# A change to a kernel

A Trainium2 kernel in raw Bass. Each change is traced through the code before it is run; then its result is given, and at the end why.

## The inputs

From the reference program:

~~~python
D_MODEL = 1024
BATCH = 1
SEQ = 256
DEPTH = 2
HEAD_DIM = 64
LRU_WIDTH = D_MODEL // 2
LRU_BLOCKS = LRU_WIDTH // HEAD_DIM
SB_HEADS = D_MODEL // 256
FOX_HEADS = D_MODEL // 256
SB_WIDTH = SB_HEADS * HEAD_DIM
FOX_WIDTH = FOX_HEADS * HEAD_DIM
D_MIX = LRU_WIDTH + SB_WIDTH + FOX_WIDTH
CONV_WIDTH = 4
LRU_C = 8.0
D_FF = 2816
Q_BLOCK = 128
N_SUB = 3
EPS = 1e-6
SPLIT_SIZES = (LRU_WIDTH, LRU_WIDTH,
               SB_WIDTH, SB_WIDTH, SB_WIDTH,
               FOX_WIDTH, FOX_WIDTH, FOX_WIDTH,
               FOX_HEADS)
N_IN = sum(SPLIT_SIZES)
SPLIT_POINTS = tuple(int(v) for v in np.cumsum(SPLIT_SIZES)[:-1])
CHUNK = 64
NEG_INF = -1e30
N_MIXERS = 4
GROUP_W = D_MODEL // N_MIXERS
D_MIX_2 = N_MIXERS * GROUP_W
POOL_WINDOWS = (2, 4, 8, 16)
N_POOL_GROUPS = len(POOL_WINDOWS)
POOL_GROUP = GROUP_W // N_POOL_GROUPS
CA_HEADS = GROUP_W // HEAD_DIM
CA_LEFT_CHUNKS = 8
CA_MAX_REL = 256
CA_REL_SIZE = CHUNK + CA_MAX_REL
SA_HEADS = GROUP_W // HEAD_DIM
def setup_inputs(seed=0):
    out = dict(first_inputs(seed))
    for name, value in second_inputs(seed + 1).items():
        if name != "x":
            out[name + "_2"] = value
    return out
def setup_inputs(seed=0):
    import zlib
    import numpy as np
    out = dict(_drawn_inputs(seed))
    spreads = {}
    factors = {'b_rgate': 8.0,
     'b_igate': 8.0,
     'g_mix_2': 3.311,
     'pool_scale_2': 4.66,
     'ca_rel_2': 2.877,
     'mla_g_cq_2': 8.0,
     'mla_g_ckv_2': 7.61,
     'g_group_2': 4.321,
     'g_ffn_2': 4.576}
    for name, (base, spread) in spreads.items():
        noise = np.random.default_rng([zlib.crc32(name.encode()), seed]).standard_normal(out[name].shape)
        drawn = base * np.exp(spread * noise) if base else spread * noise
        out[name] = jnp.asarray(drawn.astype(out[name].dtype))
    for name, factor in factors.items():
        out[name] = (out[name] * factor).astype(out[name].dtype)
    return out
~~~

## The kernel

This version passes the check below. Parts that the changes do not touch are left out, as marked.

~~~python
from contextlib import ExitStack
import numpy as np
import concourse.bass as bass
from concourse import mybir
F32 = mybir.dt.float32
F32R = mybir.dt.float32r
ALU = mybir.AluOpType
ACT = mybir.ActivationFunctionType
AX = mybir.AxisListType
D = 1024
S = 256
KD = 8
# ... lines 13 to 28 left out
CONST_SPEC = [("bd", 128), ("ntri", 128), ("partner", 96), ("rev", 128), ("cos", 256), ("sin", 256),
              ("cnt", 512), ("causal", 128), ("nones", 128), ("chunk", 256), ("sbpos", 128), ("sb01", 128),
              ("ident", 128), ("ones", 128), ("eps", 1), ("one", 1)]
CONST, NCONST = columns(CONST_SPEC)
# ... lines 33 to 47 left out
FFN_AT = {n: j for j, n in enumerate(n for n in range(NSUB) if SUBS[n][0] == "ffn")}
# ... lines 49 to 54 left out
OUT0 = {1: 0, 4: 4, 6: 8, 8: 16}
# ... lines 56 to 62 left out
def build(nc, A):
    ctx = ExitStack()
    with ctx:
        def sb(name, shape, dtype=F32):
            return ctx.enter_context(nc.sbuf_tensor(name, shape, dtype))
        def sem(name):
            return ctx.enter_context(nc.semaphore(name))
        PS = ctx.enter_context(nc.psum_tensor("PS", [128, 8, 512], F32))
# ... lines 71 to 73 left out
        HL = sb("HL", [128, KD, 320], F32R)
        pad = sb("pad", [128, 16])
        WH = sb("WH", [128, NSPLIT, HALF], F32R)
# ... lines 77 to 87 stand in the diff
        SM_ = sb("SMALL", [128, 188])
        R = sb("R", [128, S])
        CB = sb("CB", [128, D])
        SCR_N = 22248
        scr_at = nc.sbuf_base
        SCR = sb("SCR", [128, SCR_N])
        AH = nc.alloc_sbuf_tensor_at("AH", [128, NF, S], F32R, offset=scr_at)
        AL = nc.alloc_sbuf_tensor_at("AL", [128, NF, S], F32R, offset=scr_at + 4 * NF * S)
        s_slot = [sem(f"s_slot{i}") for i in range(NSLOT)]
        s_const, s_const_rest, s_vec, s_xload = sem("s_const"), sem("s_const_rest"), sem("s_vec"), sem("s_xload")
        s_gates, s_mlaw, s_poolw = sem("s_gates"), sem("s_mlaw"), sem("s_poolw")
        s_toe_sa, s_toe_ca, s_out = sem("s_toe_sa"), sem("s_toe_ca"), sem("s_out")
        s_hi, s_lo, s_half = sem("s_hi"), sem("s_lo"), sem("s_half")
        s_cload, s_cb, s_mod, s_modh = (sem("s_" + k) for k in ("cload", "cb", "mod", "modh"))
        s_astep, s_dstep = sem("s_astep"), sem("s_dstep")
# ... lines 103 to 108 stand in the diff
        s_silu, s_glu, s_ah, s_al = sem("s_silu"), sem("s_glu"), sem("s_ah"), sem("s_al")
        s_op, s_x = sem("s_op"), sem("s_x")
        s_lam, s_lame, s_wfa, s_exact = sem("s_lam"), sem("s_lame"), sem("s_wfa"), sem("s_exact")
        s_prep, s_wfh, s_zero1, s_zero2 = sem("s_prep"), sem("s_wfh"), sem("s_zero1"), sem("s_zero2")
        s_proj = sem("s_proj")
        s_asc, s_amx, s_aex = sem("s_asc"), sem("s_amx"), sem("s_aex")
        s_atr, s_apt, s_apv = sem("s_atr"), sem("s_apt"), sem("s_apv")
        s_gnsq, s_gnss, s_gnr = sem("s_gnsq"), sem("s_gnss"), sem("s_gnr")
        s_gny, s_gnh, s_gnl = sem("s_gny"), sem("s_gnh"), sem("s_gnl")
        s_u, s_gate, s_gelusq, s_gelup, s_gelu, s_sig, s_lrut, s_lrue = (sem("s_" + k) for k in (
            "u", "gate", "gelusq", "gelup", "gelu", "sig", "lrut", "lrue"))
        s_om, s_mult, s_ylru = sem("s_om"), sem("s_mult"), sem("s_ylru")
        s_wf, s_fabs, s_fln, s_F = sem("s_wf"), sem("s_fabs"), sem("s_fln"), sem("s_F")
        s_fxsq, s_fxss, s_fxr, s_fox = sem("s_fxsq"), sem("s_fxss"), sem("s_fxr"), sem("s_fox")
        s_z, s_zl, s_zs, s_cum, s_ze, s_spv, s_fsel = (sem("s_" + k) for k in ("z", "zl", "zs", "cum", "ze", "spv", "fsel"))
        s_tk, s_relu, s_wsum, s_sel = sem("s_tk"), sem("s_relu"), sem("s_wsum"), sem("s_sel")
        s_savt, s_sav, s_krp, s_gcq, s_msq, s_mss, s_mr, s_rq, s_mn, s_rope, s_qkr = (sem("s_" + k) for k in (
            "savt", "sav", "krp", "gcq", "msq", "mss", "mr", "rq", "mn", "rope", "qkr"))
        s_mq, s_mk, s_mv, s_mkv, s_mlamask, s_zcak = (sem("s_" + k) for k in ("mq", "mk", "mv", "mkv", "mlamask", "zcak"))
        s_pmix, s_poolmm = sem("s_pmix"), sem("s_poolmm")
        s_o, s_oss, s_od, s_ot, s_oh, s_ol = (sem("s_" + k) for k in ("o", "oss", "od", "ot", "oh", "ol"))
        s_op2, s_xp = sem("s_op2"), sem("s_xp")
        def const(name, n=None, rows=128):
            n = n or dict(CONST_SPEC)[name]
            return CN[0:rows, CONST[name]:CONST[name] + n]
        def vec(name, i=0, n=1):
            return VC[:, VEC[name] + i:VEC[name] + i + n]
        ident, ones, bd, ntri, partner, rev, causal, nones = (const(n) for n in (
            "ident", "ones", "bd", "ntri", "partner", "rev", "causal", "nones"))
        eps = const("eps")
        ident1 = identr[:, :].bitcast(F32)
        one = const("one")
        chunk_of = (const("chunk")[:, 128:256], const("chunk")[:, 0:256])
        def v3(ap, a):
            return ap.rearrange("p (a s) -> p a s", a=a)
        def pair(b):
            return v3(PS[:, b, :], 2)
        units, UNIT0 = [], []
        for n, (kind, l, j) in enumerate(SUBS):
            UNIT0.append(len(units))
# ... lines 149 to 158 left out
        UNIT0.append(len(units))
        loads = [("ada", i, j) for i in (4, 5, 6, 7, 0, 2, 1, 3) for j in range(2)] + [("half", 0, 0), ("half", 1, 0)]
        for n, (kind, _, _) in enumerate(SUBS):
            for t in range(NTICK[kind]):
                for j in range(2):
                    h = 2 * (UNIT0[n] + t + 1) + j
                    if h < 2 * len(units):
                        loads.append(("half", h, 0))
                    if kind != "ffn":
                        loads += [("ada", *half_panel(n, q)) for q in range(2 * ADA_N[n]) if SHARE_AT[kind][q] == h - 2 * UNIT0[n]]
                if kind == "ffn":
                    loads += [("ada", i, j) for i, j in ada_halves(n, t)]
        place = {load: p for p, load in enumerate(loads)}
# ... lines 172 to 183 left out
        def scr(n):
            a = Scratch.at
            Scratch.at += n
            assert Scratch.at <= SCR_N, Scratch.at
            return SCR[:, a:a + n]
# ... lines 189 to 195 left out
        GT = v3(scr(1024), 4)
# ... lines 197 to 202 left out
        SBL = [v3(scr(768), 2) for _ in range(2)]
# ... lines 204 to 210 left out
        SBS = [v3(scr(768), 2) for _ in range(2)]
        FT = SQ[:, 0:2, :]
# ... lines 213 to 219 stand in the diff
        YL = nc.alloc_sbuf_tensor_at("YL", [128, KD, S], F32R, offset=scr_at + 4 * KD * S)
        P2_SM = [scr(1024) for _ in range(2)]
        PT2 = v3(scr(1024), 2)
        RL = [P2_SM[1], SQ[:, :, :].rearrange("p a s -> p (a s)")]
        MSQ = v3(P2_SM[0], 4)
# ... lines 225 to 234 left out
        WKR = [nc.alloc_sbuf_tensor_at(f"WKR{t}", [128, 128 * (t + 1)], F32R, offset=wk_at + 512 * t) for t in range(2)]
# ... lines 236 to 247 left out
        TCA, TSA = [[v3(scr(1024), 4), v3(scr(512), 4)] for _ in range(2)]
# ... lines 249 to 251 left out
        CAK = SQ[:, 0:4, :]
        OT = [SQ[:, 4 + i, :] for i in range(4)]
# ... lines 254 to 298 left out
        def turn_bank(n, o):
            o -= OUT0[n]
            return 6 + o % 2 if SUBS[n][0] == "mix1" else (7, 7, 7, 7, 7, 7, 4, 5)[o]
# ... lines 302 to 309 left out
        def _(e):
# ... lines 311 to 343 left out
            for g in range(2):
                for t, done in enumerate((s_fa, s_fd)):
# ... lines 346 to 350 left out
        def _(e):
            def toeplitz(dst, table, landed_sem):
                for c in range(4):
                    a, kt = 64 * (c % 2), c // 2
                    q0 = 64 * c - 128 * kt
                    src = bass.AP(tensor=table.tensor, offset=table.offset, ap=[[1, 64], [320, 4], [1, 256 - 64 * c]])
                    e.dma_start(dst[kt][a:a + 64, :, q0:], src).then_inc(landed_sem, 16)
            for buf in (FQ, FK, SBK, LX[:, :, 0:3]):
                e.memset(buf, 0.0).then_inc(s_zero1, 1)
            e.wait_ge(s_zero1, 2)
# ... lines 361 to 371 stand in the diff
                def step(ins):
                    nonlocal count
# ... lines 374 to 376 left out
                def ts(out, a, c1, c2, op0, op1=None):
                    return e.tensor_scalar(out, a, c1, c2, op0) if op1 is None else e.tensor_scalar(out, a, c1, c2, op0, op1)
# ... lines 379 to 382 left out
                step(ts(p_, q_, 1.0 / 15, 1.0 / 13, ALU.mult, ALU.add))
                for m in (11, 9, 7, 5, 3, 1):
                    step(e.tensor_tensor(p_, p_, q_, ALU.mult))
                    step(ts(p_, p_, 1.0 / m, None, ALU.add))
                step(e.tensor_tensor(p_, p_, s_, ALU.mult))
                step(ts(p_, p_, 2.0, None, ALU.mult))
                step(e.tensor_tensor(p_, p_, z, ALU.add))
                for l in range(2):
                    ts(spl[:, 8 * l:8 * l + 4], p_[:, 4 * l:4 * l + 4], 8.0, None, ALU.mult)
                    ts(spl[:, 8 * l + 4:8 * l + 8], p_[:, 4 * l:4 * l + 4], -8.0, None, ALU.mult)
                    last = ts(SM_[:, 156 + l:157 + l], vec(f"gqk{l}"), 0.125, None, ALU.mult)
                last.then_inc(s_prep, 1)
                for l in range(2):
                    e.wait_ge(s_wfa, l + 1)
                    e.tensor_tensor(WFL[:, l, :], vec(f"wf{l}", 0, 32), WFH[:, l, :].bitcast(F32), ALU.subtract).then_inc(s_wfh, 1)
            def remainders(n):
                j = FFN_AT[n]
                for f in range(NF):
                    e.wait_ge(s_ah, NF * j + f + 1)
                    e.tensor_tensor(AL[:, f, :], G6[:, 3 + f % 3, :], AH[:, f, :].bitcast(F32), ALU.subtract).then_inc(s_al, 1)
            softplus()
            for n, (kind, l, _) in enumerate(SUBS):
# ... lines 405 to 408 left out
                if kind == "mix1":
                    e.dma_start(SW1[:, :], A[f"gates{l}"]).then_inc(s_gates, 16)
                    e.wait_ge(s_lrut, l + 1)
                    e.tensor_tensor(GT, GT, LG, ALU.mult).then_inc(s_gelu, 1)
                if kind == "mix2":
# ... lines 414 to 416 left out
                    e.dma_start(PSR, bass.AP(tensor=row.tensor, offset=row.offset, ap=[[0, 128], [1, 256]])).then_inc(s_poolw, 16)
# ... lines 418 to 422 left out
                if n == 5:
# ... lines 424 to 428 left out
                    for i, buf in enumerate((QH, KH)):
# ... lines 430 to 434 left out
        def _(e):
            def mm(out, lhsT, rhs, start=True, stop=True, skip=False):
                return e.matmul(out, lhsT, rhs, start=start, stop=stop, skip_group_check=skip)
            def cols(i, n, out, first):
# ... lines 439 to 455 left out
                else:
# ... lines 457 to 459 left out
                    e.wait_ge(s_lo, i + 1)
                    for k in range(KD):
# ... lines 462 to 473 stand in the diff
                out = PS[:, b, 0:S + 2]
                if p == 0:
# ... lines 476 to 485 left out
                for k in range(last_chunk):
                    if p == 0:
# ... lines 488 to 498 stand in the diff
                    mm(out, wh[:, k, :], HL[:, k, 0:S + 2], start=False, stop=False)
                    last = mm(out, wl[:, k, :], HH[:, k, 0:S + 2], start=False, stop=True)
                last.then_inc(s_half, 1)
            def columns(n, u, b, freed, between=None):
                if freed:
                    e.wait_ge(s_proj, PROJ0[n] + freed)
                cols(2 * UNIT0[n] + 2 * u, n, PS[:, b, 0:256], u == 2)
                if between:
                    between()
                cols(2 * UNIT0[n] + 2 * u + 1, n, PS[:, b, 256:512], False)
            def tokens(n, u, b, freed, between):
                e.wait_ge(s_proj, PROJ0[n] + freed)
                for i in range(2):
                    h = 2 * UNIT0[n] + 2 * u + i
# ... lines 513 to 526 left out
                        between()
            def turned_out(n, o):
                e.wait_ge(s_od, o + 1)
# ... lines 530 to 536 stand in the diff
                m8 = 8 * MIX_AT[n]
                for c in range(KD):
                    out = out_bank2(n, r, c)
# ... lines 540 to 545 left out
                    for j, k in enumerate(ks):
# ... lines 547 to 566 left out
            def turned_back(c):
                e.wait_ge(*((s_xg, c + 1) if c < KD - 1 else (s_xgl, 1)))
                for t in range(2):
                    last = e.transpose(PS[:, (6 if c < 4 else 0) + t, 128 * (c % 4):128 * (c % 4) + 128], XG[:, c, 128 * t:128 * t + 128], ident1)
                if c % 4 == 3:
                    last.then_inc(s_xt, 1)
            def token_sums(c):
                e.wait_ge(s_sq, 8 * NSUB - 8 + c + 1)
# ... lines 575 to 622 left out
            def mixer1(n):
# ... lines 624 to 685 left out
                def stick_sums(p):
                    e.wait_ge(s_zs, 2 * l + p + 1)
                    for h in (2 * p, 2 * p + 1):
                        c, s_ = PS[:, 2 + h, 0:384], SBS[p][:, h % 2, :]
                        mm(c, ntri, s_, start=False, stop=False, skip=True)
                        mm(c[:, 128:256], nones, s_[:, 256:384], start=False, stop=False, skip=True)
                        last = mm(v3(c, 3)[:, 0:3:2, :], identr[:, :],
                                  sbposr[:, :].rearrange("p (o k) -> p o k", o=1).to_broadcast([128, 2, 128]),
# ... lines 694 to 702 left out
                                      start=kt == 0, stop=kt == t)
                    last.then_inc(s_spv, 1)
                def recurrence_sums():
                    e.wait_ge(s_apt, r0 + 2)
                    e.wait_ge(s_gnsq, l + 1)
                    for k in range(4):
                        last = mm(PS[:, 7, 0:256], ones, GT[:, k, :], start=k == 0, stop=k == 3)
                    last.then_inc(s_gnss, 1)
                def beside_sbv():
                    fox_turn(1)
                    stick_scores(1)
                    recurrence_sums()
# ... lines 715 to 748 left out
            def mixer2(n):
# ... lines 750 to 776 left out
                def index_rows():
                    for t in range(2):
                        last = e.transpose(PS[:, 7, 128 * t:128 * t + 128], SKI[:, 128 * t:128 * t + 128], ident1)
                    last.then_inc(s_savt, 1)
                def key_partner():
                    mm(PS[0:96, 3, 0:256], partner, SKI).then_inc(s_krp, 1)
                wn, wr, wp = v3(SW2[:, 0:512], 2), v3(SW2[:, 512:768], 2), v3(SW2[:, 768:1024], 2)
                wk, wv, pw = SW2[:, 1024:1280], SW2[:, 1280:1536], SW2[:, 1536:1792]
                def query_rope():
                    e.wait_ge(s_mlaw, 16 * (l + 1))
                    for j, w in enumerate((wr, wp)):
# ... lines 788 to 797 left out
                def latent_sums():
                    e.wait_ge(s_msq, l + 1)
                    for t in range(2):
                        for k in range(2):
                            mm(PS[:, 6, 256 + t:257 + t], MSQ[:, k, 128 * t:128 * t + 128], one, start=k == 0, stop=k == 1)
                    mm(PS[:, 6, 0:256], ones, MSQ[:, 2, :]).then_inc(s_mss, 1)
                def keys():
                    e.wait_ge(s_mn, l + 1)
                    for j in range(2):
                        last = mm(PS[:, 6, 256 * j:256 * j + 256], wk[:, 128 * j:128 * j + 128], CKV)
                    last.then_inc(s_mk, 1)
# ... lines 809 to 822 left out
                def toe(s3, t, h, table):
                    for kt in range(t + 1):
                        last = mm(s3[:, h, 128 * kt:128 * kt + 128],
                                  table[kt][:, h, 128 * (t - kt):128 * (t - kt) + 128], rev, start=False, stop=kt == t, skip=True)
                    return last
                def sa_score(a, t):
# ... lines 829 to 832 left out
                    for h in range(0, 4, 512 // m):
                        per = 512 // m
                        mm(s3[:, h:h + per, :], identr[:, :], WKR[t][:, :].rearrange("p (o k) -> p o k", o=1).to_broadcast([128, per, m]),
# ... lines 836 to 940 left out
            def turned_in(rows, c, b):
                for t in range(2):
                    q = 256 * (c % 2) + 128 * t
                    last = e.transpose(PS[:, b, q:q + 128], rows[:, t, 128 * c:128 * c + 128], ident)
# ... lines 945 to 962 left out
                last = mm(PS[:, 1, j:j + 1], shift_out[:, 128 * j:128 * j + 128], one[0:1, :])
            last.then_inc(s_flip, 1)
# ... lines 965 to 971 stand in the diff
                    mixer2(n)
                else:
                    ffn(n)
        @block.scalar
        def _(e):
# ... lines 977 to 983 left out
            def hi_half(i):
                u = i // 2
                if u >= len(units):
                    return
                w = units[u][1]
                e.wait_ge(*landed(("half", i, 0)))
                if i >= NSPLIT:
                    e.wait_ge(s_half, i - NSPLIT + 1)
                e.activation(half_of(i)[0], slot_of(("half", i, 0))[:, 0:w], ACT.Copy).then_inc(s_hi, 1)
            def hi(u):
                hi_half(2 * u)
                hi_half(2 * u + 1)
            def gained(m, c):
                e.wait_ge(s_x, 8 * m - 7 + c)
                if c == 0:
                    e.wait_ge(s_ab, m + 1)
                    shift = MOD[:, 24 * m:24 * m + 8].rearrange("p (k o) -> p k o", o=1).to_broadcast([128, KD, 2])
                    e.activation(HH[:, :, S:S + 2], shift, ACT.Copy)
                e.activation(HH[:, c, 0:S], X[:, c, :], ACT.Copy, scale=AB[:, 8 * m + c:8 * m + c + 1]).then_inc(s_yh, 1)
# ... lines 1003 to 1012 stand in the diff
                    if c < KD - 1:
                        e.wait_ge(s_free, 7 * (m - 1) + c + 1)
                    else:
                        e.wait_ge(s_half, 2 * UNIT0[m] + 4)
                    e.activation(HH[:, c, 0:S], SQ[:, c, :], ACT.Identity, bias=MOD[:, 24 * m + c:24 * m + c + 1],
                                 scale=1.0).then_inc(s_hh, 1)
            def renewed(n, c):
                if c == KD - 1 and SUBS[n][0] == "ffn":
                    hi_half(2 * (UNIT0[n + 1] + 1))
# ... lines 1022 to 1025 left out
                if n + 1 == NSUB and c < KD - 1:
                    e.activation(XG[:, c, :], X[:, c, :], ACT.Copy, scale=vec("gfinal", c)).then_inc(s_xg, 1)
            def down(n):
                for u in range(NTICK[SUBS[n][0]])[-depth_of(n) // 2:]:
                    if u > NF:
                        hi(UNIT0[n] + u + 1)
                    for c in ends_in(n, u - (NTICK[SUBS[n][0]] - depth_of(n) // 2)):
                        renewed(n, c)
            def ffn(n):
                j = FFN_AT[n]
                def rounded(f):
                    e.wait_ge(s_glu, NF * j + f + 1)
                    e.activation(AH[:, f, :], G6[:, 3 + f % 3, :], ACT.Copy).then_inc(s_ah, 1)
                if n > 0:
                    hi_half(2 * UNIT0[n] + 4)
                    normalised(n)
                    hi_half(2 * UNIT0[n] + 5)
                    hi(UNIT0[n] + 3)
                    for f in range(2):
                        e.wait_ge(s_early, 2 * (n - 1) + f + 1)
                        e.activation(G6[:, 4 * f, :], G6[:, 4 * f, :], ACT.Silu, bias=SM_[:, 160 + 2 * f:161 + 2 * f],
                                     scale=1.0).then_inc(s_silu, 1)
                for f in range(2 if n > 0 else 0, NF):
                    if n > 0 and f == 2:
                        rounded(0)
                    else:
                        hi(UNIT0[n] + f + 1)
                    if f > 0:
                        rounded(f - 1)
                    if f == NF - 1:
# ... lines 1056 to 1062 stand in the diff
                    e.wait_ge(s_half, 2 * (UNIT0[n] + f) + 2)
                    e.activation(G6[:, f % 3, :], PS[:, up_bank(f), 0:256], ACT.Silu).then_inc(s_silu, 1)
                    if n == 5 and f == 2:
                        e.wait_ge(s_cload, 32)
                        e.activation(CB[:, :], CB[:, :], ACT.Silu).then_inc(s_cb, 1)
                hi_half(2 * (UNIT0[n] + NF + 1) + 1)
# ... lines 1069 to 1071 left out
            def spread(dst, b):
                src = pair(b)
                e.activation(dst[0:64, 0:4:2, :], src[0:64, :, :], ACT.Copy)
                return e.activation(dst[64:128, 1:4:2, :], src[64:128, :, :], ACT.Copy)
            def shifted(n, u, out):
                e.wait_ge(s_early, 2 * (n - 1) + u + 1)
                for j in range(2):
                    last = e.activation(out[:, j, :], out[:, j, :], ACT.Identity, bias=SM_[:, 160 + 2 * u + j:161 + 2 * u + j], scale=1.0)
                last.then_inc(s_proj, 1)
            def tile_scale(n, o):
                ss, rs = SM_[:, 112 + o % 2:113 + o % 2], SM_[:, 114 + o % 2:115 + o % 2]
                e.wait_ge(s_o, o + 1)
                step(e.activation(JK, OT[o % 4], ACT.Square, accum_out=ss))
                step(e.activation(ss, ss, ACT.Ln, bias=eps, scale=1.0 / 256))
                e.activation(rs, ss, ACT.Exp, scale=-0.5).then_inc(s_oss, 1)
            def tile_out(n, o):
                at, t = OTILES[SUBS[n][0]][o - OUT0[n]]
                e.wait_ge(s_ot, o + 1)
                for c in range(2):
                    last = e.activation(YH[:, at + c, 128 * t:128 * t + 128], PS[:, turn_bank(n, o), 256 + 128 * c:384 + 128 * c], ACT.Copy,
                                        scale=vec(gains_of(n), at + c))
                last.then_inc(s_oh, 1)
            def mixer1(n):
                l = SUBS[n][1]
                u0, h0 = UNIT0[n], 2 * UNIT0[n]
                a0, r0, p0, o0 = ATT0[n], TR0[n], PROJ0[n], OUT0[n]
                def projected(u, out, b, scale=1.0):
                    e.wait_ge(s_half, h0 + 2 * u + 2)
                    e.activation(out, pair(b), ACT.Copy, scale=scale).then_inc(s_proj, 1)
# ... lines 1101 to 1123 left out
                def by_keys(r):
                    e.wait_ge(s_atr, r0 + r + 1)
                    e.activation(PT[:, r, :], PS[:, 6 + r % 2, :], ACT.Copy).then_inc(s_apt, 1)
# ... lines 1127 to 1142 left out
                e.activation(GT, LG, ACT.Square).then_inc(s_gelusq, 1)
# ... lines 1144 to 1150 left out
                e.activation(GT, GT, ACT.Sigmoid, scale=2.0 * GELU_C).then_inc(s_lrut, 1)
# ... lines 1152 to 1184 left out
                e.activation(GT, LG, ACT.Square).then_inc(s_gnsq, 1)
# ... lines 1186 to 1189 left out
                e.activation(GT[:, 0, :], GT[:, 0, :], ACT.Exp, scale=-0.5).then_inc(s_gnr, 1)
                by_keys(2)
                stick_logs(1)
                for k in range(4):
                    e.wait_ge(s_gny, 4 * l + k + 1)
                    e.activation(YH[:, k, :], LG[:, k, :], ACT.Copy).then_inc(s_gnh, 1)
# ... lines 1196 to 1216 left out
            def mixer2(n):
# ... lines 1218 to 1222 left out
                def projected(u, out, b, scale=1.0):
                    landed_in(u)
                    e.activation(out, pair(b), ACT.Copy, scale=scale).then_inc(s_proj, 1)
# ... lines 1226 to 1245 left out
                def by_keys(r, kt, tiles):
                    e.wait_ge(s_atr, r + 1)
                    e.wait_ge(s_apv, tiles)
                    e.activation(PT2[:, kt, :], PS[:, 4 + r % 2, :], ACT.Copy).then_inc(s_apt, 1)
# ... lines 1250 to 1262 left out
                e.activation(SAK[64:128, 1, :], PS[0:64, 0, 0:256], ACT.Copy).then_inc(s_proj, 1)
# ... lines 1264 to 1268 left out
                e.activation(MSQ[:, 0:2, :], pair(1), ACT.Square).then_inc(s_proj, 1)
# ... lines 1270 to 1273 left out
                e.activation(IW, v3(PS[:, 7, 0:256], 2)[:, :, 64:72], ACT.Copy, scale=float(8 ** -0.5 * 64 ** -0.5)).then_inc(s_sav, 1)
                hi(u0 + 5)
                landed_in(4)
                e.activation(MSQ[:, 2, :], PS[:, 0, 0:256], ACT.Square).then_inc(s_msq, 1)
                e.activation(CKV, PS[:, 0, 0:256], ACT.Copy).then_inc(s_proj, 1)
# ... lines 1279 to 1286 left out
                e.wait_ge(s_mss, l + 1)
# ... lines 1288 to 1290 left out
                e.activation(MSQ[:, 3, :], MSQ[:, 3, :], ACT.Exp, scale=-0.5).then_inc(s_mr, 1)
# ... lines 1292 to 1295 left out
                e.activation(MV, pair(7), ACT.Copy).then_inc(s_mkv, 1)
# ... lines 1297 to 1323 left out
                e.activation(CAK[64:128, 1:4:2, :], src[64:128, :, :], ACT.Copy).then_inc(s_proj, 1)
# ... lines 1325 to 1355 left out
            e.activation(SM_[:, 136:144], SM_[:, 128:136], ACT.Exp, scale=-1.0).then_inc(s_lame, 1)
# ... lines 1357 to 1362 left out
            for t in range(2):
                e.activation(xr_rows[:, t, :], x_rows[:, t, :], ACT.Copy, scale=rs0[:, t:t + 1]).then_inc(s_xr, 1)
            def input_columns(b):
                e.wait_ge(s_xt, b + 1)
                e.activation(X[:, 2 * b:2 * b + 2, :], pair(2 + b % 2), ACT.Copy).then_inc(s_x0, 1)
            def scaled(c):
                e.wait_ge(s_xt, 4 + c // 2 + 1)
                xr = PS[:, 4 + c // 2, 256 * (c % 2):256 * (c % 2) + 256]
                e.activation(SQ[:, c, :], xr, ACT.Copy, scale=AB[:, c:c + 1]).then_inc(s_xn, 1)
            def rounded_in(c):
                e.wait_ge(s_xn, c + 1)
                e.wait_ge(s_mod, 4 + c // 2 + 1)
                e.activation(HH[:, c, 0:S], SQ[:, c, :], ACT.Identity, bias=MOD[:, c:c + 1], scale=1.0).then_inc(s_hh, 1)
# ... lines 1376 to 1383 left out
            e.activation(shift_out, PS[0:1, 0, 0:256], ACT.Copy).then_inc(s_row, 1)
# ... lines 1385 to 1389 left out
            for i in range(2):
                e.activation(WFH[:, i, :], vec(f"wf{i}", 0, 32), ACT.Copy).then_inc(s_wfa, 1)
# ... lines 1392 to 1406 left out
            e.activation(rs0, rs1, ACT.Copy).then_inc(s_frs, 1)
            for g in range(2):
                e.wait_ge(s_xt, 8 + g + 1)
                e.activation(OUT[:, 0, 512 * g:512 * g + 512], PS[:, (6, 0)[g], :], ACT.Copy, scale=rs1[:, 0:1]).then_inc(s_fa, 1)
        @block.vector
        def _(e):
# ... lines 1413 to 1417 left out
            def ts(out, a, s1, s2, op0, op1):
                return e.tensor_scalar(out, a, s1, s2, op0) if s2 is None else e.tensor_scalar(out, a, s1, s2, op0, op1)
# ... lines 1420 to 1423 left out
            def lo_half(i):
# ... lines 1425 to 1430 left out
                tt(wl, slot_of(("half", i, 0))[:, 0:w], wh.bitcast(F32), ALU.subtract).then_inc(s_lo, 1)
# ... lines 1432 to 1456 left out
            def norm(m):
                e.wait_ge(s_r, m)
                for c in range(KD):
                    gain = AB[:, 8 * m + c:8 * m + c + 1]
                    stt(SQ[:, c, :], X[:, c, :], gain, R[:, :], ALU.mult, ALU.mult).then_inc(s_xn, 1)
            def h_rest(m, k):
                e.wait_ge(s_hh, 8 * m + k + 1)
                stt(HL[:, k, 0:S], SQ[:, k, :], MOD[:, 24 * m + k:24 * m + k + 1], HH[:, k, 0:S].bitcast(F32), ALU.add,
                    ALU.subtract).then_inc(s_hl, 1)
# ... lines 1466 to 1468 left out
            def gained(m, c):
# ... lines 1470 to 1473 left out
                stt(HL[:, c, 0:S], X[:, c, :], AB[:, 8 * m + c:8 * m + c + 1], HH[:, c, 0:S].bitcast(F32), ALU.mult,
                    ALU.subtract).then_inc(s_yl, 1)
            def early(n, u, out):
                e.wait_ge(s_r, n)
                e.wait_ge(s_half, 2 * (UNIT0[n] + u) + 2)
# ... lines 1479 to 1494 left out
            def down(n):
# ... lines 1496 to 1498 left out
                for t in range(first, NTICK[kind]):
                    if t > NF:
                        lo(UNIT0[n] + t + 1)
                    for c in ends_in(n, t - first):
                        residual(n, c)
                        if n == NSUB - 1 and c == KD - 1:
                            e.wait_ge(s_x, 8 * NSUB)
                            ts(XG[:, c, :], X[:, c, :], vec("gfinal", c), None, ALU.mult, None).then_inc(s_xgl, 1)
# ... lines 1507 to 1509 left out
            def ffn(n):
                j = FFN_AT[n]
                def product(f):
# ... lines 1513 to 1515 left out
                    if n > 0 and f < 2:
                        ins = stt(G6[:, 3 + f, :], G6[:, 4 * f + 1, :], SM_[:, 161 + 2 * f:162 + 2 * f], G6[:, 4 * f, :], ALU.add, ALU.mult)
# ... lines 1518 to 1520 left out
                if n > 0:
                    lo(UNIT0[n] + 1)
                    norm(n)
                    lo_half(2 * UNIT0[n] + 4)
                    normalised(n)
                    lo_half(2 * UNIT0[n] + 5)
                    early(n, 0, G6[:, 0:2, :])
                    early(n, 1, G6[:, 4:6, :])
                for f in range(2 if n > 0 else 0, NF):
                    lo(UNIT0[n] + f + 1)
# ... lines 1531 to 1533 left out
                        product(f - 1)
                    ada(n, f)
                product(NF - 1)
# ... lines 1537 to 1547 stand in the diff
                e.wait_ge(s_oh, o + 1)
                for c in range(2):
                    last = stt(YL[:, at + c, q], PS[:, turn_bank(n, o), 256 + 128 * c:384 + 128 * c], vec(gains_of(n), at + c),
                               YH[:, at + c, q].bitcast(F32), ALU.mult, ALU.subtract)
# ... lines 1552 to 1556 left out
            def renewal(n):
                u0 = UNIT0[n]
# ... lines 1559 to 1573 left out
            def mixer1(n):
                l = SUBS[n][1]
                u0 = UNIT0[n]
                a0, r0, p0, o0 = ATT0[n], TR0[n], PROJ0[n], OUT0[n]
                cw, cbv = VEC[f"convw{l}"], VEC[f"convb{l}"]
                F0, F1 = FT[0:4, 0, :], FT[0:4, 1, :]
                def conv(i):
                    e.wait_ge(s_proj, p0 + i // 2 + 1)
                    step(ts(U[:, i, :], LX[:, i, 3:259], VC[:, cw + 12 + i:cw + 13 + i], VC[:, cbv + i:cbv + i + 1],
# ... lines 1583 to 1605 left out
                def stick_tile(t):
                    e.wait_ge(s_spv, 2 * l + t + 1)
                    e.tensor_copy(OT[2 + t], PS[:, 2 + t, 0:256]).then_inc(s_o, 1)
# ... lines 1609 to 1633 left out
                tt(GT, GT, LG, ALU.mult).then_inc(s_gelup, 1)
# ... lines 1635 to 1646 left out
                step(stt(F0, F0, 0.0, F1, ALU.min, ALU.subtract))
# ... lines 1648 to 1650 left out
                ts(FK[64:68, :, :], every, -1.0, None, ALU.mult, None)
                ts(FQ[96:100, :, :], every, 1.0, None, ALU.mult, None).then_inc(s_F, 1)
# ... lines 1653 to 1665 left out
                tt(LG, U, GT, ALU.mult).then_inc(s_ylru, 1)
# ... lines 1667 to 1669 left out
                for k in range(4):
                    stt(LG[:, k, :], LG[:, k, :], vec(f"gmix{l}", k), GT[:, 0, :], ALU.mult, ALU.mult).then_inc(s_gny, 1)
# ... lines 1672 to 1674 left out
                for k in range(4):
                    e.wait_ge(s_gnh, 4 * l + k + 1)
                    tt(YL[:, k, :], LG[:, k, :], YH[:, k, :].bitcast(F32), ALU.subtract).then_inc(s_gnl, 1)
# ... lines 1678 to 1685 stand in the diff
                gates(n)
                partial(n, 0)
                partial(n, 1)
                share(n, 3)
                partial(n, 2)
# ... lines 1691 to 1698 stand in the diff
                partial(n, 5)
                tile_rest(n, o0 + 3)
                lo_half(2 * u0 + 25)
# ... lines 1702 to 1705 left out
            def mixer2(n):
                l = SUBS[n][1]
                u0 = UNIT0[n]
                a0, r0, p0, o0 = ATT0[n], TR0[n], PROJ0[n], OUT0[n]
                rq = SM_[:, 118:120]
# ... lines 1711 to 1730 left out
                def selected(t):
# ... lines 1732 to 1734 left out
                    ts(WKR[t][:, :], wk, BIG, -BIG, ALU.mult, ALU.add).then_inc(s_sel, 1)
# ... lines 1736 to 1754 left out
                def latent_norm():
                    e.wait_ge(s_mr, l + 1)
                    stt(CKV, CKV, vec(f"gckv{l}"), MSQ[:, 3, :], ALU.mult, ALU.mult).then_inc(s_mn, 1)
# ... lines 1758 to 1766 left out
                def tile_free(o):
                    if o >= o0 + 4:
                        e.wait_ge(s_ot, o - 3)
# ... lines 1770 to 1777 left out
                def pooled(t, o):
                    e.wait_ge(s_poolmm, 2 * l + t + 1)
                    tile_free(o)
                    tt(OT[o % 4], PS[:, 6, 0:256], PSR, ALU.mult).then_inc(s_o, 1)
                def pool_sums(part):
# ... lines 1783 to 1793 left out
                    else:
# ... lines 1795 to 1798 left out
                        tt(U2, U2, PU[:, :, 16:272], ALU.subtract).then_inc(s_pmix, 1)
                ts(SM_[:, 120:122], vec(f"gcq{l}", 0, 2), float(96 ** -0.5), None, ALU.mult, None).then_inc(s_gcq, 1)
# ... lines 1801 to 1826 left out
                pool_sums(1)
                attended2(a0, o0)
# ... lines 1829 to 1852 stand in the diff
                lo_half(2 * u0 + 22)
                maxima2(a0 + 4, 0)
                partial(n, 0)
                share(n, 1)
# ... lines 1857 to 1876 stand in the diff
                partial(n, 6)
                tile_rest(n, o0 + 7)
# ... lines 1879 to 1882 left out
            stt(SM_[:, 128:136], vec("lam", 0, 8), -1.0, vec("lam", 0, 8), ALU.mult, ALU.max).then_inc(s_lam, 1)
# ... lines 1884 to 1887 left out
            step(ts(SM_[:, 164:172], SM_[:, 136:144], 2.0, None, ALU.add, None))
            ts(SM_[:, 128:136], vec("lam", 0, 8), -1.0, 0.0, ALU.mult, ALU.max)
            e.reciprocal(SM_[:, 164:172], SM_[:, 164:172]).then_inc(s_lamr, 1)
# ... lines 1891 to 1920 left out
            for g in range(2):
                e.wait_ge(s_xt, 8 + g + 1)
                ts(OUT[:, 1, 512 * g:512 * g + 512], PS[:, (7, 1)[g], :], rs1[:, 1:2], None, ALU.mult, None).then_inc(s_fd, 1)
# ... lines 1924 to 2074 left out
~~~

## The check

Each version is built for the chip and then run in the instruction-level simulator with its race detector on. The run must end, and the outputs must be finite and agree with the reference within bounds. A version can fail by a data race, a semaphore race, a deadlock, NaN or inf, wrong values, a read of memory that it has not written, or a refusal by the build. The simulator fills memory that was never written with NaN and refuses most reads of bytes that still belong to an earlier tile. The race detector takes semaphore waits and drains, with what follows from them, as order. Queue order serves between TensorE's matmuls and transposes, except in the row-tile case below; on another engine it does not order a compute instruction's write after an earlier compute instruction's read, whatever the distance. It also counts as data races, when nothing orders them, two engines on one PSUM bank and 32-partition quadrant, reads included; two matmuls from different row tiles of one tiling mode into one bank and quadrant; and two Pool instructions in which different Q7 cores both read or both write the same 16 partitions, the cores being counted from each operand's start partition. A wait on an engine's compute instruction covers its earlier compute instructions. Most reads of SBUF or PSUM bytes last written under another tensor's name are refused, padding included.

## Change 1, to the kernel above

~~~diff
--- before.py
+++ after.py
@@ -77,11 +77,13 @@
         WL = sb("WL", [128, NSPLIT, HALF], F32R)
         WFH = sb("WFH", [128, 2, 32], F32R)
         WFL = sb("WFL", [128, 2, 32], F32R)
+        sq_at = nc.sbuf_base
         SQ = sb("SQ", [128, KD, S])
+        SH, SL = (nc.alloc_sbuf_tensor_at(k, [128, S], F32R, offset=sq_at + 4 * S * i) for i, k in enumerate(("SH", "SL")))
         cn_at = nc.sbuf_base
         CN = sb("CN", [128, NCONST])
-        identr, causalr, sbposr = (nc.alloc_sbuf_tensor_at(k + "r", [128, 128], F32R, offset=cn_at + 4 * CONST[k])
-                                   for k in ("ident", "causal", "sbpos"))
+        identr, causalr, sbposr, onesr = (nc.alloc_sbuf_tensor_at(k + "r", [128, 128], F32R, offset=cn_at + 4 * CONST[k])
+                                          for k in ("ident", "causal", "sbpos", "ones"))
         VC = sb("VC", [128, NVEC])
         MOD = sb("MOD", [128, 240])
         AB = sb("AB", [128, 88])
@@ -103,6 +105,7 @@
         s_xr, s_xg, s_xgl, s_fss, s_frs, s_fa, s_fd = (sem("s_" + k) for k in ("xr", "xg", "xgl", "fss", "frs", "fa", "fd"))
         s_cc, s_shift, s_row, s_flip = (sem("s_" + k) for k in ("cc", "shift", "row", "flip"))
         s_xt, s_x0, s_sq, s_ss, s_r = sem("s_xt"), sem("s_x0"), sem("s_sq"), sem("s_ss"), sem("s_r")
+        s_sqh, s_sql = sem("s_sqh"), sem("s_sql")
         s_xn, s_hh, s_hl = sem("s_xn"), sem("s_hh"), sem("s_hl")
         s_ab, s_yh, s_yl, s_psum, s_free, s_early = (sem("s_" + k) for k in ("ab", "yh", "yl", "psum", "free", "early"))
         s_pstep, s_lamr = sem("s_pstep"), sem("s_lamr")
@@ -213,7 +216,6 @@
         assert Scratch.at <= SCR_N - 512
         Scratch.at = SCR_N - 512
         JK = scr(256)
-        DG = [scr(128) for _ in range(2)]
         Scratch.at = 0
         scr(4096)
         YH = nc.alloc_sbuf_tensor_at("YH", [128, KD, S], F32R, offset=scr_at)
@@ -361,11 +363,13 @@
             for rows in (FQ[64:68, :, :], FK[96:100, :, :]):
                 e.dma_start(rows.rearrange("p a s -> p (a s)"), A["onehead"]).then_inc(s_fsel, 16)
             def square_sums(m):
-                for c in range(1, KD - 1):
+                for c in range(1, KD):
                     e.wait_ge(s_sq, 8 * m - 7 + c)
                     if c > 1:
-                        e.wait_ge(s_psum, 6 * m + c - 7)
+                        e.wait_ge(s_psum, 7 * m + c - 8)
                     e.tensor_tensor(SQ[:, c, :], SQ[:, c - 1, :], SQ[:, c, :], ALU.add).then_inc(s_psum, 1)
+                e.wait_ge(s_sqh, m)
+                e.tensor_tensor(SL[:, :], SQ[:, KD - 1, :], SH[:, :].bitcast(F32), ALU.subtract).then_inc(s_sql, 1)
             def softplus():
                 z, x, s_, q_, p_ = SM_[:, 128:136], SM_[:, 136:144], SM_[:, 164:172], SM_[:, 172:180], SM_[:, 180:188]
                 count = 0
@@ -462,12 +466,11 @@
                         last = mm(out, wl[:, k, :], HH[:, k, 0:S], start=False, stop=k == KD - 1)
                 last.then_inc(s_half, 1)
             def sum_squares(m):
-                e.wait_ge(s_psum, 6 * m)
+                e.wait_ge(s_sql, m)
                 if m > 1:
                     e.wait_ge(s_r, m - 1)
-                mm(PS[:, 6, 0:256], ones, SQ[:, KD - 2, :], start=True, stop=False)
-                e.wait_ge(s_sq, 8 * m)
-                mm(PS[:, 6, 0:256], ones, SQ[:, KD - 1, :], start=False, stop=True).then_inc(s_ss, 1)
+                mm(PS[:, 6, 0:256], onesr[:, :], SH[:, :], start=True, stop=False)
+                mm(PS[:, 6, 0:256], onesr[:, :], SL[:, :], start=False, stop=True).then_inc(s_ss, 1)
             def early(n, p, b):
                 i = 2 * UNIT0[n] + p
                 wh, wl = (v3(w, KD) for w in half_of(i))
@@ -488,11 +491,12 @@
                         e.wait_ge(s_yl, 8 * (n - 1) + k + 1)
                     mm(out, wh[:, k, :], HH[:, k, 0:S + 2], start=k == 0, stop=False)
                     mm(out, wh[:, k, :], HL[:, k, 0:S + 2], start=False, stop=False)
+                if p == 1:
+                    sum_squares(n)
                 e.wait_ge(s_lo, i + 1)
                 for k in range(last_chunk):
                     last = mm(out, wl[:, k, :], HH[:, k, 0:S + 2], start=False, stop=k == KD - 1)
                 if p == 0:
-                    sum_squares(n)
                     k = KD - 1
                     e.wait_ge(s_yl, 8 * n)
                     mm(out, wh[:, k, :], HH[:, k, 0:S + 2], start=False, stop=False)
@@ -530,7 +534,7 @@
                 if tile_ahead(n, o) >= 0:
                     e.wait_ge(s_ol, tile_ahead(n, o) + 1)
                 for c in range(2):
-                    last = mm(PS[:, turn_bank(n, o), 256 + 128 * c:384 + 128 * c], OT[o % 4][:, 128 * c:128 * c + 128], DG[o % 2])
+                    last = e.transpose(PS[:, turn_bank(n, o), 256 + 128 * c:384 + 128 * c], OT[o % 4][:, 128 * c:128 * c + 128], ident1)
                 last.then_inc(s_ot, 1)
             def out_round(n, r, between):
                 ks, hr = ROUNDS[SUBS[n][0]][r], down_half(n) + r * len(ROUNDS[SUBS[n][0]][0])
@@ -965,7 +969,7 @@
             for n, (kind, l, _) in enumerate(SUBS):
                 if n == 1:
                     e.wait_ge(s_const_rest, 16)
-                    e.wait_ge(s_exact, 3)
+                    e.wait_ge(s_exact, 4)
                 if kind == "mix1":
                     mixer1(n)
                 elif kind == "mix2":
@@ -1003,10 +1007,12 @@
             def square(m, c):
                 e.activation(SQ[:, c, :], X[:, c, :], ACT.Square).then_inc(s_sq, 1)
             def norm(m):
+                e.wait_ge(s_psum, 7 * m)
+                e.activation(SH[:, :], SQ[:, KD - 1, :], ACT.Copy).then_inc(s_sqh, 1)
+                hi_half(2 * UNIT0[m] + 3)
                 e.wait_ge(s_ss, m)
                 step(e.activation(R[:, :], PS[:, 6, 0:256], ACT.Ln, bias=eps, scale=1.0 / D))
                 e.activation(R[:, :], R[:, :], ACT.Exp, scale=-0.5).then_inc(s_r, 1)
-                hi_half(2 * UNIT0[m] + 3)
             def normalised(m):
                 for c in range(KD):
                     e.wait_ge(s_xn, 8 * m + c + 1)
@@ -1056,7 +1062,7 @@
                         hi_half(2 * (UNIT0[n] + NF + 1))
                     if n == 0 and f == 16:
                         e.wait_ge(s_const_rest, 16)
-                        for exact, k in ((identr, "ident"), (causalr, "causal"), (sbposr, "sbpos")):
+                        for exact, k in ((identr, "ident"), (causalr, "causal"), (sbposr, "sbpos"), (onesr, "ones")):
                             e.activation(exact[:, :], const(k), ACT.Copy).then_inc(s_exact, 1)
                     if f >= 3:
                         e.wait_ge(s_al, NF * j + f - 2)
@@ -1537,11 +1543,9 @@
                 lo_half(2 * (UNIT0[n] + NF + 1))
                 lo_half(2 * (UNIT0[n] + NF + 1) + 1)
                 down(n)
-            def diagonal(n, o):
+            def unit_rows(n, o):
                 e.wait_ge(s_oss, o + 1)
-                if o >= OUT0[n] + 2:
-                    e.wait_ge(s_ot, o - 1)
-                ts(DG[o % 2], ident1, SM_[:, 114 + o % 2:115 + o % 2], None, ALU.mult, None).then_inc(s_od, 1)
+                ts(OT[o % 4], OT[o % 4], SM_[:, 114 + o % 2:115 + o % 2], None, ALU.mult, None).then_inc(s_od, 1)
             def tile_rest(n, o):
                 at, t = OTILES[SUBS[n][0]][o - OUT0[n]]
                 q = slice(128 * t, 128 * t + 128)
@@ -1678,8 +1682,8 @@
                 fox_tile(0)
                 fox_tile(1)
                 share(n, 2)
-                diagonal(n, o0)
-                diagonal(n, o0 + 1)
+                unit_rows(n, o0)
+                unit_rows(n, o0 + 1)
                 lo(u0 + 11)
                 tile_rest(n, o0)
                 tile_rest(n, o0 + 1)
@@ -1691,8 +1695,8 @@
                 stick_tile(0)
                 stick_tile(1)
                 partial(n, 3)
-                diagonal(n, o0 + 2)
-                diagonal(n, o0 + 3)
+                unit_rows(n, o0 + 2)
+                unit_rows(n, o0 + 3)
                 lo_half(2 * u0 + 24)
                 partial(n, 4)
                 tile_rest(n, o0 + 2)
@@ -1829,24 +1833,24 @@
                 largest(1, (0, 1, 2))
                 pooled(0, o0 + 1)
                 lo(u0 + 9)
-                diagonal(n, o0)
+                unit_rows(n, o0)
                 maxima2(a0 + 2, 0)
-                diagonal(n, o0 + 1)
+                unit_rows(n, o0 + 1)
                 largest(1, (3, 4))
                 attended2(a0 + 1, o0 + 2)
                 largest(1, (5, 6, 7))
                 tile_rest(n, o0)
                 pooled(1, o0 + 3)
                 selected(1)
-                diagonal(n, o0 + 2)
+                unit_rows(n, o0 + 2)
                 attended2(a0 + 2, o0 + 4)
                 lo_half(2 * u0 + 20)
                 tile_rest(n, o0 + 1)
-                diagonal(n, o0 + 3)
+                unit_rows(n, o0 + 3)
                 maxima2(a0 + 3, 1)
                 lo_half(2 * u0 + 21)
                 tile_rest(n, o0 + 2)
-                diagonal(n, o0 + 4)
+                unit_rows(n, o0 + 4)
                 gates(n)
                 share(n, 0)
                 tile_rest(n, o0 + 3)
@@ -1857,20 +1861,20 @@
                 lo_half(2 * u0 + 23)
                 attended2(a0 + 3, o0 + 5)
                 partial(n, 1)
-                diagonal(n, o0 + 5)
+                unit_rows(n, o0 + 5)
                 maxima2(a0 + 5, 1)
                 attended2(a0 + 4, o0 + 6)
                 partial(n, 2)
                 share(n, 2)
                 tile_rest(n, o0 + 4)
-                diagonal(n, o0 + 6)
+                unit_rows(n, o0 + 6)
                 partial(n, 3)
                 share(n, 3)
                 attended2(a0 + 5, o0 + 7)
                 lo_half(2 * u0 + 24)
                 partial(n, 4)
                 tile_rest(n, o0 + 5)
-                diagonal(n, o0 + 7)
+                unit_rows(n, o0 + 7)
                 partial(n, 5)
                 lo_half(2 * u0 + 25)
                 tile_rest(n, o0 + 6)
~~~

### Trace

1. The diff, in order:
   - SH and SL (F32R, [128,256]) are laid over SQ[:,0] and SQ[:,1]. `onesr` is laid over the CN bytes of "ones".
   - New semaphores s_sqh and s_sql.
   - DG is removed.
   - Pool `square_sums` runs c=1..7 and then writes SL. s_psum now counts 7 per m.
   - PE `sum_squares` waits s_sql and runs two F32R matmuls into bank 6. Its call moves from early p=0 to p=1.
   - `turned_out` becomes a transpose by `ident1`.
   - The s_exact wait goes from 3 to 4.
   - ACT `norm` writes SH and runs hi_half before waiting s_ss.
   - ACT also writes `onesr` in the n=0, f=16 block.
   - `diagonal` becomes `unit_rows`, which scales OT in place.

2. s_psum counts. With m=1, c=1 waits only s_sq 2. c=2 waits s_psum 7+2-8=1, and c=7 waits 6. After c=7 the count is 7, which is what `e.wait_ge(s_psum, 7 * m)` asks. With m=2, c=2 waits 8, that is 7 from m=1 plus one. s_sq at c=7 is 8m-7+7=8m, all eight squares. The counts agree.

3. Does SH overwrite SQ[:,0] too early? Pool's only read of SQ[:,0] is at c=1, and ACT waits for 7m increments, so that read has ended. SL overwrites SQ[:,1], which Pool last read at c=2. That read is followed by s_psum, then ACT's wait, then s_sqh, then Pool's wait on s_sqh. This is an order through semaphores, so no Pool queue order is needed. SQ[:,7], read by both ACT and Pool, was written at c=7 and is covered in the same way.

4. Names on the SQ bytes. SH is written by ACT under SH, then read by Pool and PE under SH. SL is written by Pool under SL and read by PE under SL. Next, DVE `norm` waits s_r m, which follows s_ss m and hence both matmuls, and writes `SQ[:, c, :]` for all c from 0 to 7. Readers of SQ[:,0] and SQ[:,1] such as `h_rest` then find bytes last written under SQ. This pair closes.

5. Could the moved hi_half hang? ACT issues s_sqh before hi_half(2U+3), so Pool can reach s_sql and PE can run `sum_squares` while ACT waits. The s_half wait inside is 2U+4-NSPLIT; NSPLIT's value is left out. Even at NSPLIT=2 it asks for 2U+2, the end of p=1. That end needs s_sql and lo half 2U+1, neither of which depends on this hi_half. DVE ran lo(U+1), which needs this hi half, before its s_r wait already. No cycle appears in the printed lines.

6. PE operands. F32R ones and F32R SH/SL give fp32 sums. SH is the rounded value and SL the remainder, so little precision goes. The group is opened in bank 6 while the early group is open in bank b. The Trainium skill's PSUM page says first_mm clears bits only over its own bank, so this is harmless where b is not 6; the calls that set b are left out. Bank 6 is written later in TensorE's order than before, behind all the waits of early p=0.

7. `unit_rows`. It waits s_oss o+1, which ACT raises after squaring OT and computing rs, so the in-place write follows ACT's read. PE waits s_od before transposing. Is rs slot 114+o%2 overwritten by tile o+2 first? ACT's tile_scale(o+2) waits s_o o+3. In mixer2, unit_rows(o0) precedes attended2 o0+2, unit_rows(o0+1) precedes pooled o0+3, and unit_rows(o0+5) precedes attended2 o0+7. In mixer1 both first calls precede the stick tiles. OT slot reuse waits s_ot through tile_free. Transposing OT scaled per row gives the same product as multiplying by the diagonal. The removed s_ot wait guarded only DG.

8. `onesr`. ACT reads const("ones") under CN and writes the same bytes as `onesr` at n=0, f=16, after s_const_rest. Does `sum_squares` read it in order? It waits s_sql, which follows Pool's wait on s_sqh, an ACT instruction later than the `onesr` write. Ordered, and the name matches: PE reads `onesr[:, :]`.

9. Who else reads those bytes afterwards? The setup line still gives `ident, ones, bd, ... = (const(n) ...)`, and const returns `CN[0:rows, ...]`, so `ones` is a view named CN. For the identity the kernel has a separate `ident1 = identr[:, :].bitcast(F32)` for later fp32 reads, and the printed `turned_in` that uses `ident` transposes rows for the input. The diff adds no such view of `onesr` and leaves `ones` unchanged.

10. Later readers of `ones`, quoted: `mm(PS[:, 7, 0:256], ones, GT[:, k, :], ...)` in recurrence_sums of mixer1, and `mm(PS[:, 6, 0:256], ones, MSQ[:, 2, :])` in latent_sums of mixer2. OUT0 lists mixers at n = 1, 4, 6 and 8, all after n=0. Before mixer1 PE waits `s_exact, 4`, so all four exact copies have certainly been made. At recurrence_sums with n=1, the 128 columns of CN "ones" (512 bytes per partition) were last written under `onesr`. Could a later write under CN restore them? No printed line writes the "ones" columns under CN after the copy. The values are still 1.0, but the check refuses most reads of bytes last written under another tensor's name.

11. Weighing. Semaphore counts, the aliasing of SQ, the moved matmuls and the row scaling all hold on the printed lines. The `ones` read in mixer1 happens on every schedule and comes at the first mixer, before any output can be compared. The forecast is a refused read at the recurrence sums of subblock 1.

Verdict before the run: it reads memory that it has not written, or goes out of bounds (chance of passing: 7 in 100).

### Result

The version read memory that it had not written, or went out of bounds.

~~~text
RuntimeError: Attempt to read data for sbuf tensor CN (id: 18) accessed memory that's potentially conflicting with
  - onesr_54 (line 85, 
~~~

## Trying a fix

Steps 9 and 10 found it. The message refuses a read of CN (id: 18) conflicting with `onesr_54`, the tensor of line 85; the rest is cut off. Later TensorE readers need the `onesr` bytes under that name, so `ones` is rebound beside the `s_exact` wait.

~~~diff
--- before.py
+++ after.py
@@ -438,4 +438,5 @@
         @block.tensor
         def _(e):
+            nonlocal ones
             def mm(out, lhsT, rhs, start=True, stop=True, skip=False):
                 return e.matmul(out, lhsT, rhs, start=start, stop=stop, skip_group_check=skip)
@@ -971,4 +972,5 @@
                     e.wait_ge(s_const_rest, 16)
                     e.wait_ge(s_exact, 4)
+                    ones = onesr[:, :].bitcast(F32)
                 if kind == "mix1":
                     mixer1(n)
~~~

From n = 1 on, TensorE reads `ones` through `onesr`, in `recurrence_sums`, `latent_sums` and any left-out reader, after the wait for all four copies. A TensorE reader before n = 1 keeps the CN name. No space or count changes. The risks are a left-out CN reader late in subblock 0 or on another engine, and a second fault in the moved sums or `hi_half` that the refusal hid. A pass is likely. Chance of passing: 84 in 100.

The patched version passed the check.

The run confirms that the rebound `ones` ends the refusal and that no second fault lay behind it; it was not run on a chip. The patch only quiets the check: TensorE reads the same bytes in the same order, under the writer's name. It gives up no overlap and no part of the change. Another place to mend is where `ones` is built: a separately named view there, with the TensorE readers from n = 1 on switched to it, would spare the `nonlocal`. That left-out lines might read `ones` was a guess.

## Why change 1 failed

The rule is the check's own: most reads of bytes last written under another tensor's name are refused. Before the change nothing wrote the "ones" columns under a second name. The refusal concerns names only: by the code, the copy of 1.0 is ordered before PE's later reads by the wait on `s_exact`, so a chip would read ones either way (not run).

The trace in hindsight. Steps 8 to 10 decided it. The message does not name the matmul that read first, so "refused read at the recurrence sums" stays likely. Step 5 rested on NSPLIT, whose value is left out, and step 6 on the left-out calls that set b. The patched version keeps the moved `hi_half` and `sum_squares` calls, the new semaphores, the SH and SL aliasing and the in-place row scaling, so its pass settles those doubts for the simulator.

To carry over. When a change adds a second tensor name over existing bytes and writes through it, list every later read through the old name, including views made once at the top, and check which name wrote the bytes last.
